# A change to a kernel

A Trainium2 kernel in raw Bass. Each change is traced through the code before it is run; then its result is given, and at the end why.

## The inputs

From the reference program:

~~~python
D_MODEL = 1024
BATCH = 1
SEQ = 512
DEPTH = 1
DEC_BATCH = 1
DEC_SEQ = 1024
PAST_LEN = 128
D_RWKV = 512
RWKV_HEAD = 64
RWKV_HEADS = D_RWKV // RWKV_HEAD
W_LORA = 32
A_LORA = 32
G_LORA = 96
GN_EPS = 64e-5
C_CONV = 512
CONV_W = 31
LN_EPS = 1e-5
N_BRANCHES = 2
N_EXPERTS = 16
D_FF_EXPERT = 1024
CAPACITY_FACTOR = 2
RMS_EPS = 1e-6
RWKV_COLS = 3 * D_RWKV + 2 * W_LORA + 2 * A_LORA + G_LORA
IN_COLS = RWKV_COLS + 2 * C_CONV + N_BRANCHES * D_MODEL
kernel_name = "hybrid_rwkv7_conformer_ec_moe_encoder"
_drawn_inputs = setup_inputs
def setup_inputs(seed: int = 0) -> dict:
    key = jax.random.key(seed)
    ks = jax.random.split(key, 32)
    L, D, E, F = DEPTH, D_MODEL, N_EXPERTS, D_FF_EXPERT
    f32 = jnp.float32
    nrm = lambda k, shape, s: jax.random.normal(k, shape, f32) * s
    return {
        "x_prompt": nrm(ks[0], (BATCH, SEQ, D), 1.0),
        "x_sample": nrm(ks[1], (DEC_BATCH, DEC_SEQ, D), 1.0),
        "norm_mix": 1.0 + nrm(ks[2], (L, D), 0.05),
        "w_in": nrm(ks[3], (L, D, IN_COLS), D ** -0.5),
        "shift_mu_prev": jax.random.uniform(ks[4], (L, RWKV_COLS), f32, 0.0, 0.5),
        "shift_mu_next": jax.random.uniform(ks[5], (L, RWKV_COLS), f32, 0.0, 0.5),
        "decay_w0": jax.random.uniform(ks[6], (L, 2, D_RWKV), f32, -5.0, -1.0),
        "decay_up": nrm(ks[7], (L, 2, W_LORA, D_RWKV), 0.1),
        "iclr_a0": nrm(ks[8], (L, 2, D_RWKV), 0.1),
        "iclr_up": nrm(ks[9], (L, 2, A_LORA, D_RWKV), 0.1),
        "gate_up": nrm(ks[10], (L, G_LORA, D_RWKV), G_LORA ** -0.5),
        "k_k": 0.85 + nrm(ks[11], (L, D_RWKV), 0.05),
        "k_a": 1.0 + nrm(ks[12], (L, D_RWKV), 0.05),
        "r_k": nrm(ks[13], (L, RWKV_HEADS, RWKV_HEAD), 0.1),
        "lnx_w": 1.0 + nrm(ks[14], (L, D_RWKV), 0.05),
        "lnx_b": nrm(ks[15], (L, D_RWKV), 0.02),
        "w_o_rwkv": nrm(ks[16], (L, D_RWKV, D), D_RWKV ** -0.5),
        "dw_kernel": nrm(ks[17], (L, CONV_W, C_CONV), CONV_W ** -0.5),
        "dw_bias": nrm(ks[18], (L, C_CONV), 0.02),
        "conv_ln_w": 1.0 + nrm(ks[19], (L, C_CONV), 0.05),
        "conv_ln_b": nrm(ks[20], (L, C_CONV), 0.02),
        "w_o_conv": nrm(ks[21], (L, C_CONV, D), C_CONV ** -0.5),
        "w_out": nrm(ks[22], (L, D, D), D ** -0.5),
        "norm_ffn": 1.0 + nrm(ks[23], (L, D), 0.05),
        "router_w": nrm(ks[24], (L, D, E), D ** -0.5),
        "router_b": nrm(ks[25], (L, E), 0.01),
        "exp_w_gate": nrm(ks[26], (L, E, D, F), D ** -0.5),
        "exp_w_up": nrm(ks[27], (L, E, D, F), D ** -0.5),
        "exp_w_down": nrm(ks[28], (L, E, F, D), F ** -0.5),
        "norm_final": 1.0 + nrm(ks[29], (D,), 0.05),
    }
def setup_inputs(seed=0):
    import zlib
    import numpy as np
    out = dict(_drawn_inputs(seed))
    spreads = {}
    factors = {'decay_up': 4.592,
     'iclr_a0': 3.725,
     'k_k': 3.644,
     'k_a': 2.898,
     'lnx_w': 3.434,
     'lnx_b': 7.835,
     'dw_bias': 4.051,
     'conv_ln_b': 5.72,
     'router_b': 25.484,
     'conv_ln_w': 3.485,
     'norm_ffn': 2.703}
    for name, (base, spread) in spreads.items():
        noise = np.random.default_rng([zlib.crc32(name.encode()), seed]).standard_normal(out[name].shape)
        drawn = base * np.exp(spread * noise) if base else spread * noise
        out[name] = __import__('jax').numpy.asarray(drawn.astype(out[name].dtype))
    for name, factor in factors.items():
        out[name] = (out[name] * factor).astype(out[name].dtype)
    return out
~~~

## The kernel

This version passes the check below. Parts that the changes do not touch are left out, as marked.

~~~python
import numpy as np
import concourse.bass as bass
from concourse import mybir
from contextlib import ExitStack
F32 = mybir.dt.float32
U32 = mybir.dt.uint32
F32R = mybir.dt.float32r
ALU = mybir.AluOpType
ACT = mybir.ActivationFunctionType
AXIS = mybir.AxisListType
P = 128
D = 1024
KD = D // P
T_PROMPT, T_SAMPLE = 512, 1024
T = T_PROMPT + T_SAMPLE
BLK = 512
NB = T // BLK
DR = 512
HEADS, HD = 8, 64
HP = DR // P
# ... lines 21 to 23 left out
CC = 512
CT = CC // P
# ... lines 26 to 30 left out
CH = 64
# ... lines 32 to 68 left out
    put("eps", np.tile(np.array([[RMS_EPS, GN_EPS, LN_EPS, 0.0]]), (P, 1)))
    t = np.arange(HD)
    for d in range(2):
        after = t[:, None] > t[None, :] if d == 0 else t[:, None] < t[None, :]
# ... lines 73 to 89 left out
class Chain:
    def __init__(self, eng, sem):
        self.eng, self.sem, self.base, self.n = eng, sem, 0, 0
# ... lines 93 to 97 left out
    def link(self, ins):
        self.count(ins)
        self.wait()
# ... lines 101 to 113 left out
def allocate(nc, ctx, g):
    g.sb = lambda name, shape, dt=F32: ctx.enter_context(nc.sbuf_tensor(name, shape, dt))
    g.banks = ctx.enter_context(nc.psum_tensor("bank", [P, 8 * BLK], F32))
    g.bank = [g.banks[:, i * BLK:(i + 1) * BLK] for i in range(8)]
# ... lines 118 to 127 left out
    g.conv_dram = nc.dram_tensor("conv_dram", (P, CT, T), F32).ap()
# ... lines 129 to 180 left out
def project(nc, a, g):
    with ExitStack() as ctx:
        sb = lambda name, shape, dt=F32: ctx.enter_context(nc.sbuf_tensor(name, shape, dt))
        sem = nc.alloc_semaphore
# ... lines 185 to 215 left out
        squared, halved, summed, logged, rooted, normed = (
            sem(f"p_{n}") for n in ("squared", "halved", "summed", "logged", "rooted", "normed"))
# ... lines 218 to 234 left out
        bank = lambda t, b: g.bank[3 * (t % 2) + b]
# ... lines 236 to 238 left out
        tok = lambda b: slice(b * BLK, (b + 1) * BLK)
# ... lines 240 to 267 left out
        with nc.Block() as block:
# ... lines 269 to 360 left out
                            mm = nc.tensor.matmul(g.bank[6 + b % 2][:], g.c("ones"), square[b][h][:, k, :],
                                                  start=(h == 0 and k == 0), stop=(h == 1 and k == many - 1))
# ... lines 363 to 503 left out
            def _(act):
                def high(t):
                    act.wait_ge(w_in, 16 * (t + 1))
                    if t >= 2:
                        act.wait_ge(projected, t - 1)
                    nc.scalar.activation(w_high[t % 2][:], w[:], ACT.Copy).then_inc(w_high_done, 1)
# ... lines 510 to 514 left out
                def root(b):
                    act.wait_ge(summed, 2 * b + 2)
                    act.wait_ge(normed, KD * b)
                    nc.scalar.activation(inv, g.bank[6 + b % 2][:], ACT.Ln, bias=g.c("eps", 0, 1),
                                         scale=1.0 / D).then_inc(logged, 1)
# ... lines 520 to 582 left out
                def rates(p):
                    hp, b, d = piece(p)
                    for n, (out, free) in enumerate(((f0, l_a), (f1, v_b))):
# ... lines 586 to 589 left out
                        nc.scalar.activation(out, unit_bank(number["rate", p, n])[:], ACT.Sigmoid,
                                             bias=g.v(("decay_w0", "iclr_a0")[n], HP * d + hp)).then_inc(a_rate, 1)
# ... lines 592 to 603 left out
                def bonus(q):
                    hp, b = divmod(q, NB)
                    act.wait_ge(m_bonus, q + 1)
                    nc.scalar.activation(g.bonus[:, 4 * b:4 * b + 4, 2 * hp:2 * hp + 2],
                                         unit_bank(number["bonus", q, 0])[:, 0:8].rearrange("p (n h) -> p n h", h=2),
                                         ACT.Copy).then_inc(a_bonus, 1)
                def stage(unit):
# ... lines 611 to 618 left out
                    nc.scalar.activation(TM[m % 2], unit_bank(number[unit])[:].rearrange("p (n c) -> p n c", n=4),
                                         ACT.Copy).then_inc(a_stage, 1)
                def key_squares(hp):
# ... lines 622 to 625 left out
                    for b in range(NB):
                        nc.scalar.activation((f0, f1, f2)[b], nkk[:, tok(b)], ACT.Square).then_inc(a_square, 1)
                def key_norms(hp):
                    for b in range(NB):
                        f = (f0, f1, f2)[b]
                        act.wait_ge(v_max, NB * hp + b + 1)
                        nc.scalar.activation(f, f, ACT.Ln).then_inc(a_norm, 1)
                    for b in range(NB):
                        f = (f0, f1, f2)[b]
                        act.wait_ge(a_norm, 2 * NB * hp + b + 1)
                        nc.scalar.activation(f, f, ACT.Exp, scale=-0.5).then_inc(a_norm, 1)
# ... lines 637 to 669 left out
            def _(dve):
                ch = Chain(dve, dve_step)
                tt, ts, stt = nc.vector.tensor_tensor, nc.vector.tensor_scalar, nc.vector.scalar_tensor_tensor
                def fold(b):
                    for h in range(2):
                        dve.wait_ge(squared, 2 * b + h + 1)
                        v = square[b][h]
                        tt(v[:, 0:2, :], v[:, 0:2, :], v[:, 2:4, :], ALU.add).then_inc(halved, 1)
# ... lines 678 to 682 left out
                def scale(b, ks):
                    for k in ks:
                        stt(x[b][:, k, :], x[b][:, k, :], g.v("norm_mix", k), inv, ALU.mult, ALU.mult).then_inc(normed, 1)
# ... lines 686 to 690 left out
                for b in range(NB):
                    dve.wait_ge(rooted, b + 1)
# ... lines 693 to 751 left out
                def key_normalise(hp):
                    for b in range(NB):
                        dve.wait_ge(a_norm, 2 * NB * hp + NB + b + 1)
                        stt(nkk[:, tok(b)], nkk[:, tok(b)], -1.0, (f0, f1, f2)[b], ALU.mult, ALU.mult).then_inc(v_nkk, 1)
# ... lines 756 to 762 left out
                def factors(p):
# ... lines 764 to 778 left out
                    if d:
                        ch.link(tt(f4, f4, k_first, ALU.add))
                        stt(f4, f4, g.v("r_k", hp), val[:, tok(b)], ALU.mult, ALU.mult).then_inc(v_w, 1)
# ... lines 782 to 807 left out
def scan(nc, a, g):
# ... lines 809 to 813 left out
    with ExitStack() as ctx:
        sb = lambda name, shape, dt=F32: ctx.enter_context(nc.sbuf_tensor(name, shape, dt))
        sem = nc.alloc_semaphore
# ... lines 817 to 831 left out
        XX = many("xx", [P, HP, 2, CH])
# ... lines 833 to 835 left out
        GH = two("gh", [P, HP, 2 * CH])
        FU = two("fu", [P, HEADS, 2, CH])
        YS = many("ys", [P, HEADS * HD])
# ... lines 839 to 844 stand in the diff
        l_g, x_out = [sem(f"s_l_g{s}") for s in range(2)], [sem(f"s_x_out{s}") for s in range(2)]
# ... lines 846 to 850 left out
        bank = g.bank
        banks = g.banks.rearrange("p (k f) -> p k f", f=BLK)
        t_bank = lambda d: bank[d][:, 0:HP * CH].rearrange("p (h c) -> p h c", c=CH)
        x_bank = lambda d: bank[2 + d].rearrange("p (h x c) -> p h x c", x=2, c=CH)
        EARLY, LATE = (4, 5), (6, 7)
# ... lines 856 to 861 stand in the diff
        def chunk_of(d, i):
            return i if d == 0 else NCH - 1 - i
        def inner(d, i):
            at = i % 2 if d == 0 else 1 - i % 2
            return slice(at * CH, (at + 1) * CH)
# ... lines 867 to 875 left out
        with nc.Block() as block:
            @block.sync
            def _(sp):
# ... lines 879 to 931 left out
                def compact(i):
                    m = i // 2
                    sp.wait_ge(x_out[m % 2], 16 * (m // 2 + 1))
                    for d in DIRS:
                        if i >= 2:
                            sp.wait_ge(p_x[d], i - 1)
                        at = ((i % 2) * 2 + d) * HEADS * BLOCKS
# ... lines 939 to 946 stand in the diff
                diagonal(0)
# ... lines 948 to 988 left out
                        values(i + 1)
# ... lines 990 to 995 stand in the diff
                    s = i % 2
# ... lines 997 to 1002 left out
                    else:
                        pe.wait_ge(a_x[d], i * LEVELS + n)
                        x = XX
# ... lines 1006 to 1110 left out
                def body(i):
# ... lines 1112 to 1133 left out
                    if pre:
                        products_c(i + AHEAD)
# ... lines 1136 to 1145 stand in the diff
                    solve(d, NCH - 1)
                for d in DIRS:
# ... lines 1148 to 1151 left out
            def _(act):
                def copy(out, in_):
                    return nc.scalar.activation(out, in_, ACT.Copy)
                def solved(d, i):
# ... lines 1156 to 1158 left out
                    copy(GH[d][:].rearrange("p h c -> p (h c)"), bank[EARLY[d]][:]).then_inc(a_g[d], 1)
# ... lines 1160 to 1168 left out
                def out(d, i):
# ... lines 1170 to 1172 left out
                    copy(YS[d][i % 2][HD:P, :], bank[LATE[d]][HD:P, :]).then_inc(a_y[d], 1)
                def store(d, i):
                    act.wait_ge(a_y[d], i + 1)
                    rows = slice(chunk_of(d, i) * CH, (chunk_of(d, i) + 1) * CH)
                    act.dma_start(g.y_dram[d, rows, :], YS[d][i % 2][HD:P, :]).then_inc(y_out[d][i % 2], 16)
                def receptance(j):
                    for d in DIRS:
                        featured(act, d, j)
                        if j >= RING:
                            act.wait_ge(v_f[d], j - RING + 1)
# ... lines 1183 to 1191 stand in the diff
                    for d in DIRS:
                        level_x(d, i, 0)
# ... lines 1194 to 1207 left out
            def _(pool):
# ... lines 1209 to 1211 left out
                def invert(m):
# ... lines 1213 to 1218 left out
                    for q in range(BASE - 2, 0, -1):
# ... lines 1220 to 1223 left out
                        ch.link(tt(x[:, 0:q, q + 1:BASE], x[:, 0:q, q + 1:BASE], part, ALU.add))
                    nc.gpsimd.tensor_copy(XB[s][:, :, 0, :], x.rearrange("p r c -> p c r")).then_inc(p_c, 1)
                def expand(d, i):
# ... lines 1227 to 1231 left out
                    tt(X0[d][s][:].rearrange("p h x (b c) -> p (h x) b c", c=BASE),
# ... lines 1233 to 1238 stand in the diff
                invert(1)
# ... lines 1240 to 1245 left out
            def _(dve):
# ... lines 1247 to 1286 left out
                def level_n(d, i, n):
                    dve.wait_ge(m_n[d], i * LEVELS + (n + 1))
                    if n >= 1 or i >= 1:
                        dve.wait_ge(m_x[d], i * LEVELS + n)
# ... lines 1291 to 1296 stand in the diff
                    dve.wait_ge(v_c[d], i + 1)
                    dve.wait_ge(l_k[d][i % 2], 16 * (i // 2 + 1))
                    src = banks[:, LATE[0]:LATE[1] + 1, :].rearrange("p r (h x c) -> p h r x c", x=2, c=CH)
                    for x, add in enumerate((PRE[d][i % 2], PY[d][i % RING])):
                        ins = tt(FU[d][:, :, x, :].rearrange("p (h r) c -> p h r c", r=2), src[:, :, :, x, :],
                                 add[:].rearrange("p (h r) c -> p h r c", r=2), ALU.add)
# ... lines 1303 to 1359 left out
MIX_ORDER = (1, 2, 0)
MIX_TILES = 2 * KD
def mixing(nc, a, g):
    QT = BLK // P
    SLOTS = MIX_TILES * NB
    SEG = 2 * E
    with ExitStack() as ctx:
        sb = lambda name, shape, dt=F32: ctx.enter_context(nc.sbuf_tensor(name, shape, dt))
        sem = nc.alloc_semaphore
# ... lines 1369 to 1371 left out
        m_high, m_low = sb("x_m_high", [P, KD, BLK], F32R), sb("x_m_low", [P, KD, BLK], F32R)
        y_high, y_low = sb("x_y_high", [P, HP, BLK], F32R), sb("x_y_low", [P, HP, BLK], F32R)
        c_high, c_low = sb("x_c_high", [P, CT, BLK], F32R), sb("x_c_low", [P, CT, BLK], F32R)
        xt = sb("x_xt", [P, KD, BLK])
# ... lines 1376 to 1382 stand in the diff
        vt = [sb(f"x_vt{j}", [P, DR]) for j in range(QT)]
# ... lines 1384 to 1387 left out
        sg, gup = sb("x_sg", [GLORA, BLK]), sb("x_gup", [GLORA, DR])
# ... lines 1389 to 1391 left out
        lgt = sb("x_lgt", [E, BLK])
# ... lines 1393 to 1404 left out
        sg_in, gup_in, cv_in, ln_in, c_in = (sem(f"x_{n}") for n in ("sg_in", "gup_in", "cv_in", "ln_in", "c_in"))
# ... lines 1406 to 1409 left out
        p_sum, p_weighed, p_shifted = sem("x_p_sum"), sem("x_p_weighed"), sem("x_p_shifted")
# ... lines 1411 to 1419 stand in the diff
        shifted, exped, weighed, aff_t, filled, picked, picked_t, kept = (
# ... lines 1421 to 1423 left out
        tok = lambda n: slice(MIX_ORDER[n] * BLK, (MIX_ORDER[n] + 1) * BLK)
        rows = lambda n, q: slice(MIX_ORDER[n] * BLK + q * P, MIX_ORDER[n] * BLK + (q + 1) * P)
        cols = lambda q: slice(q * P, (q + 1) * P)
# ... lines 1427 to 1431 left out
        small_bank, turn_bank = g.bank[4], g.bank[6]
        gate_bank = lambda q: g.bank[(5, 7)[q % 2]]
        x_bank = g.banks[:, 5 * BLK:7 * BLK]
# ... lines 1435 to 1441 stand in the diff
            def _(sp):
# ... lines 1443 to 1446 left out
                def load_gates(i):
# ... lines 1448 to 1450 left out
                    sp.dma_start(ga[i % 3][:], gates[0, j, :, tok(n)]).then_inc(g_in[i % 3], 16)
                    sp.dma_start(gb[i % 3][:], gates[1, j, :, tok(n)]).then_inc(g_in[i % 3], 16)
                def load_x0(i):
# ... lines 1454 to 1456 left out
                    sp.dma_start(x0[i % 3][:], a["xT"][:, o, tok(n)]).then_inc(x0_in[i % 3], 16)
                def load_y(n, q):
                    t = QT * n + q
                    if n >= 1:
                        sp.wait_ge(turned, t - QT + 1)
                    sp.dma_start(ya[q][:], g.y_dram[0, rows(n, q), :]).then_inc(y_in[q], 16)
                    sp.dma_start(vt[q][:], g.v_tok[rows(n, q), :]).then_inc(y_in[q], 16)
                def load_yb(n, q):
                    t = QT * n + q
                    if t >= 2:
                        sp.wait_ge(p_sum, t - 1)
                    sp.dma_start(yb[q % 2][:], g.y_dram[1, rows(n, q), :]).then_inc(yb_in[q % 2], 16)
                def load_sg(n):
                    if n >= 1:
                        sp.wait_ge(gate, QT * n)
                    sp.dma_start(sg[:], g.sg_dram[:, tok(n)]).then_inc(sg_in, 16)
                def load_cv(n):
                    if n >= 1:
                        sp.wait_ge(c_split, CT * n)
                    sp.dma_start(cv[:], g.conv_dram[:, :, tok(n)]).then_inc(cv_in, 16)
                def store_x(n, q):
                    sp.wait_ge(x_copied, QT * n + q + 1)
                    sp.dma_start(g.xacc[rows(n, q), :], x_at(n, q)).then_inc(x_stored[q % 2], 16)
# ... lines 1480 to 1492 stand in the diff
                load_yb(0, 2)
                load_yb(0, 3)
# ... lines 1495 to 1527 left out
            def _(pool):
# ... lines 1529 to 1532 left out
                def both(n, q):
# ... lines 1534 to 1536 left out
                    tt(ya[q][:], ya[q][:], yb[q % 2][:], ALU.add).then_inc(p_sum, 1)
                def weigh(n, q):
                    t = QT * n + q
                    pool.wait_ge(normed, t + 1)
                    tt(ya[q][:], ya[q][:], lnw[:], ALU.mult).then_inc(p_weighed, 1)
                    pool.wait_ge(extra, t + 1)
                    tt(vt[q][:], vt[q][:], lnb[:], ALU.add).then_inc(p_shifted, 1)
                def conv_low(n, i):
                    pool.wait_ge(c_high_done, CT * n + i + 1)
                    tt(c_low[:, i, :], cv[:, i, :], c_high[:, i, :].bitcast(F32), ALU.subtract).then_inc(c_split, 1)
# ... lines 1547 to 1556 left out
                pool.dma_start(rw[:], a["router_w"]).then_inc(c_in, 16)
                pool.dma_start(rb[:], a["router_b"].to_broadcast([P, E])).then_inc(c_in, 16)
                pool.dma_start(norm[:], a["norms"][0:1, :].to_broadcast([P, D])).then_inc(c_in, 16)
# ... lines 1560 to 1572 stand in the diff
                for s in range(SLOTS):
                    n, j = divmod(s, MIX_TILES)
# ... lines 1575 to 1581 left out
                pool.wait_ge(c_in, 48)
# ... lines 1583 to 1585 left out
            def _(pe):
                def gate_up(n, q):
# ... lines 1588 to 1594 left out
                    elif n == 1:
                        pe.wait_ge(done, QT * n - 1 + q)
                    nc.tensor.matmul(gate_bank(q)[:], sg[:, cols(q)], gup[:], start=True, stop=True).then_inc(gate, 1)
                def turn(n, q):
# ... lines 1599 to 1602 left out
                    if t >= 1:
                        pe.wait_ge(y_split, t)
# ... lines 1605 to 1632 stand in the diff
                        mm.then_inc(scored, 1)
                def turn_logits(n):
                    pe.wait_ge(lg_copied, n + 1)
# ... lines 1636 to 1674 left out
                def branches(s, n, j):
# ... lines 1676 to 1681 left out
                    for i in range(CT):
                        if j == 0:
                            pe.wait_ge(c_split, CT * n + i + 1)
# ... lines 1685 to 1690 left out
                def out(s, n, o):
# ... lines 1692 to 1696 left out
                    for k in range(KD):
                        if o == 0:
                            pe.wait_ge(m_split, KD * n + k + 1)
# ... lines 1700 to 1709 stand in the diff
                gate_up(0, 3)
                turn(0, 2)
                turn(0, 3)
                for s in range(SLOTS):
                    n, j = divmod(s, MIX_TILES)
                    more, back = n + 1 < NB, n >= 1
                    if j < KD:
# ... lines 1717 to 1719 left out
                        if j < QT and back:
# ... lines 1721 to 1732 stand in the diff
                        if o >= 1:
# ... lines 1734 to 1736 left out
                        if not more and o == KD - 2:
                            turn_picks(1, top, first)
                        if more:
# ... lines 1740 to 1752 left out
            def _(act):
                def high(s):
                    act.wait_ge(w_in[s % 2], 16 * (s // 2 + 1))
                    if s >= 2:
                        act.wait_ge(tiles, s - 1)
                    nc.scalar.activation(w_high[s % 2][:], w[s % 2][:], ACT.Copy).then_inc(w_high_done, 1)
                def mix_high(n, j):
                    i = KD * n + j
                    act.wait_ge(mixed, i + 1)
# ... lines 1762 to 1792 stand in the diff
                    nc.scalar.activation(small[q][:, 2, :], small[q][:, 1, :], ACT.Sqrt, bias=g.c("eps", 1, 1),
                                         scale=1.0 / HD).then_inc(rooted, 1)
                def y_top(n, q):
# ... lines 1796 to 1798 left out
                    nc.scalar.activation(y_high[:, :, cols(q)], turn_bank.rearrange("p (h c) -> p h c", c=P), ACT.Copy)\
                      .then_inc(y_high_done, 1)
                def logits_out(n):
                    act.wait_ge(scored, n + 1)
                    nc.scalar.activation(lgt[:], small_bank[0:E, :], ACT.Copy).then_inc(lg_copied, 1)
                def x_square(n, q):
# ... lines 1805 to 1815 left out
                    nc.scalar.activation(junk[:], bank, ACT.Square, accum_out=rs[:, 0, q:q + 1]).then_inc(x_squared, 1)
                def x_copy(n, q):
# ... lines 1818 to 1822 left out
                    nc.scalar.activation(x[q % 2][:], x_bank, ACT.Copy).then_inc(x_copied, 1)
                def x_root(n, q):
                    act.wait_ge(x_squared, QT * n + q + 1)
                    nc.scalar.activation(rs[:, 1, q:q + 1], rs[:, 0, q:q + 1], ACT.Sqrt, bias=g.c("eps", 0, 1),
                                         scale=1.0 / D).then_inc(x_rooted, 1)
                def exponent(n):
# ... lines 1829 to 1846 stand in the diff
                for q in range(1, QT):
                    y_top(0, q)
                for s in range(SLOTS):
                    n, j = divmod(s, MIX_TILES)
                    more, back = n + 1 < NB, n >= 1
                    if s >= 1 and s + 1 < SLOTS:
                        high(s + 1)
                    if 1 <= j <= KD:
                        mix_high(n, j - 1)
                    if back:
# ... lines 1857 to 1861 left out
                            x_root(n - 1, j - 1)
# ... lines 1863 to 1878 stand in the diff
                            y_top(n + 1, j - 12)
# ... lines 1880 to 1886 left out
            def _(dve):
                ch = Chain(dve, dve_step)
                tt, ts, stt = nc.vector.tensor_tensor, nc.vector.tensor_scalar, nc.vector.scalar_tensor_tensor
                def mix(n, j):
# ... lines 1891 to 1898 left out
                    tt(ga[i % 3][:], ga[i % 3][:], gb[i % 3][:], ALU.add).then_inc(mixed, 1)
# ... lines 1900 to 1903 left out
                def add_x(n, o):
# ... lines 1905 to 1910 left out
                    tt(xt[:, o, :], out_bank(o)[:], x0[i % 3][:], ALU.add).then_inc(x_done, 1)
                def centre(n, q):
                    dve.wait_ge(p_sum, QT * n + q + 1)
                    ch.link(nc.vector.tensor_reduce(small[q][:, 0, :], heads(ya[q]), AXIS.X, ALU.add))
                    stt(heads(ya[q]), each(small[q][:, 0, :]), -1.0 / HD, heads(ya[q]), ALU.mult, ALU.add)\
                        .then_inc(centred, 1)
                def variance(n, q):
                    dve.wait_ge(squared, QT * n + q + 1)
                    nc.vector.tensor_reduce(small[q][:, 1, :], heads(sq[q]), AXIS.X, ALU.add).then_inc(summed, 1)
                def normalise(n, q):
# ... lines 1921 to 1923 left out
                    dve.wait_ge(rooted, t + 1)
                    ch.link(nc.vector.reciprocal(small[q][:, 3, :], small[q][:, 2, :]))
                    tt(heads(ya[q]), heads(ya[q]), each(small[q][:, 3, :]), ALU.mult).then_inc(normed, 1)
                def finish(n, q):
# ... lines 1928 to 1930 left out
                    ch.link(tt(ya[q][:], ya[q][:], vt[q][:], ALU.add))
                    dve.wait_ge(gate, t + 1)
                    tt(ya[q][:], gate_bank(q)[:], ya[q][:], ALU.mult).then_inc(done, 1)
                def y_rest(n, q):
# ... lines 1935 to 1950 stand in the diff
                def x_copy(n, q):
# ... lines 1952 to 1956 left out
                def x_invert(n, q):
                    dve.wait_ge(x_rooted, QT * n + q + 1)
                    nc.vector.reciprocal(rs[:, 2, q:q + 1], rs[:, 1, q:q + 1]).then_inc(inverted, 1)
                    dve.wait_ge(inverted, QT * n + q + 1)
                def x_norm(n, q):
                    t = QT * n + q
                    dve.wait_ge(x_copied, t + 1)
                    stt(h[q % 2][:], x[q % 2][:], rs[:, 2, q:q + 1], norm[:], ALU.mult, ALU.mult).then_inc(h_done, 1)
# ... lines 1965 to 1992 left out
                def join(best, where, first, pick, rest, diff, here, far, width):
# ... lines 1994 to 1998 left out
                    ch.link(nc.vector.tensor_copy(rest[here, :], first[far, :]))
                    ch.link(stt(diff[here, :], rest[here, back], float(width), first[here, :], ALU.add, ALU.subtract))
                    ch.link(tt(diff[here, :], diff[here, :], pick[here, :], ALU.mult))
                    stt(first[here, :], rest[here, back], float(width), diff[here, :], ALU.add, ALU.subtract)\
                        .then_inc(picked, 1)
                def keep(n):
                    dve.wait_ge(picked_t, 2 - n)
                    r = slice(0, CAP[n])
                    nc.vector.tensor_copy(g.gate[r, n, :], score_bank[r, 0:E])
# ... lines 2008 to 2020 stand in the diff
                finish(0, 0)
# ... lines 2022 to 2033 left out
                dve.wait_ge(c_in, 48)
# ... lines 2035 to 2038 left out
                for s in range(SLOTS):
                    n, j = divmod(s, MIX_TILES)
                    more, back = n + 1 < NB, n >= 1
# ... lines 2042 to 2049 left out
                    if back:
# ... lines 2051 to 2055 left out
                        if j == 5:
                            weights(n - 1)
# ... lines 2058 to 2069 stand in the diff
                        if 0 <= at < QT:
                            centre(n + 1, at)
# ... lines 2072 to 2075 left out
                        if at in (1, 2):
                            for i in range(2):
                                conv_low(n + 1, 2 * (at - 1) + i)
# ... lines 2079 to 2103 left out
def experts(nc, a, g):
    SLOTS = CAP[0] + CAP[1]
    UNITS, RING = 12, 6
    with ExitStack() as ctx:
        sb = lambda name, shape, dt=F32: ctx.enter_context(nc.sbuf_tensor(name, shape, dt))
        sem = nc.alloc_semaphore
# ... lines 2110 to 2113 left out
        xt = sb("e_xt", [P, KD, 2, SLOTS], F32R)
# ... lines 2115 to 2127 left out
        up_done, copied, summed, silu_done, hid_done, hid_high_done, hid_split = (
            sem(f"e_{n}") for n in ("up_done", "copied", "summed", "silu_done", "hid_done", "hid_high_done", "hid_split"))
# ... lines 2130 to 2138 left out
        squared, rooted, inverted, normed = (sem(f"e_{n}") for n in ("squared", "rooted", "inverted", "normed"))
# ... lines 2140 to 2143 left out
        with nc.Block() as block:
            @block.sync
            def _(sp):
# ... lines 2147 to 2158 left out
                for t in range(NT):
                    sp.wait_ge(normed, t + 1)
# ... lines 2161 to 2164 left out
            def _(pool):
# ... lines 2166 to 2171 left out
                def add(e):
                    apart(pool, g, scaled, 4 * e + 4)
                    for n in range(2):
                        pool.indirect_dma_start(g.xacc, bass.IndirectOffsetOnAxis(ap=put[n][:], axis=0), ye[n][:],
                                                None, compute_op=ALU.add).then_inc(added, 16)
# ... lines 2177 to 2270 left out
            def _(act):
                def weights_high(e, n):
# ... lines 2273 to 2279 left out
                    nc.scalar.activation(w_high[n % RING][:], w[n % RING][:], ACT.Copy).then_inc(w_high_done, 1)
                def hidden_high(e, f):
                    act.wait_ge(hid_done, e * FT + (f + 1))
                    nc.scalar.activation(hid_parts[:, f, 0:SLOTS], hid[f % 2][:], ACT.Copy).then_inc(hid_high_done, 1)
                def tokens_high(e, q):
                    act.wait_ge(turned, e * 4 + (q + 1))
                    nc.scalar.activation(xt[:, 2 * q:2 * q + 2, 0, :],
                                         g.bank[4 + q][:, 0:2 * SLOTS].rearrange("p (k c) -> p k c", k=2),
                                         ACT.Copy).then_inc(x_high, 1)
# ... lines 2289 to 2295 left out
                def square(t):
                    act.wait_ge(x_in[t], 16)
                    if t:
                        act.wait_ge(squared, t)
                    nc.scalar.activation(junk[:], x_out[t], ACT.Square, accum_out=stats[:, t, 0:1]).then_inc(squared, 1)
                def root(lo, hi):
                    act.wait_ge(squared, hi)
                    nc.scalar.activation(stats[:, lo:hi, 1], stats[:, lo:hi, 0], ACT.Sqrt, bias=g.c("eps", 0, 1),
                                         scale=1.0 / D).then_inc(rooted, 1)
                def row_root(n):
# ... lines 2306 to 2310 left out
                    nc.scalar.activation(stats[r, t, 1:2], stats[r, t, 0:1], ACT.Sqrt, bias=g.c("eps", 0, 1, rows=r),
                                         scale=1.0 / D).then_inc(row_rooted, 1)
# ... lines 2313 to 2359 left out
            def _(dve):
# ... lines 2361 to 2382 left out
                def scale(e):
# ... lines 2384 to 2556 left out
~~~

## The check

Each version is built for the chip and then run in the instruction-level simulator with its race detector on. The run must end, and the outputs must be finite and agree with the reference within bounds. A version can fail by a data race, a semaphore race, a deadlock, NaN or inf, wrong values, a read of memory that it has not written, or a refusal by the build. The simulator fills memory that was never written with NaN and refuses most reads of bytes that still belong to an earlier tile.

## Change 1, to the kernel above

~~~diff
--- before.py
+++ after.py
@@ -839,6 +839,19 @@
         GB = [sb(f"gb{s}", [P, BASE, BASE]) for s in range(2)]
         XB = [sb(f"xb{s}", [P, BASE, 2, BASE]) for s in range(2)]
         outer, outer_v = sb("outer", [P, BASE, BASE]), sb("outer_v", [P, BASE, BASE])
+        cv_own = sb("cv_own", [P, CT, BLK])
+        flat3 = lambda v: v.rearrange("p a b -> p (a b)")
+        flat4 = lambda v: v.rearrange("p a b c -> p (a b c)")
+        CV = [[cv_own[:, i, :] for i in range(CT)],
+              [YS[i // 2][i % 2][:] for i in range(CT)],
+              [flat4(FU[i // 2][:])[:, (i % 2) * BLK:(i % 2 + 1) * BLK] for i in range(CT)]]
+        CSQ = [flat3(GH[i][:]) for i in range(2)]
+        c_mu, c_inv = flat4(XX[0][1][:]), flat4(XX[1][1][:])
+        c_in = [sem(f"s_c_in{n}") for n in range(NB)]
+        c_sum, c_mean, c_centred, c_squared, c_var, c_logged, c_rooted, c_normed, c_silu, c_out = (
+            sem(f"s_c_{n}") for n in ("sum", "mean", "centred", "squared", "var", "logged", "rooted", "normed", "silu",
+                                      "out"))
+        c_pieces = (1, CT, 2)
         mask_in, decayed = sem("s_mask_in"), sem("s_decayed")
         l_f, l_t, l_k, l_v, l_x, y_out = (sems4(n) for n in ("l_f", "l_t", "l_k", "l_v", "l_x", "y_out"))
         g_out = sems4("g_out")
@@ -856,6 +869,7 @@
         FILL = [EARLY, (0, 1), (2, 3)]
         def pair_of(j, part):
             return FILL[(3 * j + part) % 3] if j < AHEAD else EARLY
+        tok = lambda n: slice(n * BLK, (n + 1) * BLK)
         def mk(name, at=0, n=None):
             base, full = CON[name]
             return masks[:, base - N_CON + at:base - N_CON + at + (full if n is None else n)]
@@ -939,8 +953,22 @@
                         src = g.x_dram[m, at:at + HEADS * BLOCKS, :]
                         sp.dma_start(XC[d][i % 2][:].rearrange("p h x c -> p h (x c)"),
                                      src.rearrange("(h k) (p e) -> (k p) h e", h=HP, p=BASE)).then_inc(l_x[d][i % 2], 16)
+                def convolved(n):
+                    of = g.conv_dram[:, :, tok(n)]
+                    if n == 0:
+                        sp.dma_start(cv_own[:], of).then_inc(c_in[n], 16)
+                    elif n == 1:
+                        for i in range(CT):
+                            sp.dma_start(CV[n][i], of[:, i, :]).then_inc(c_in[n], 16)
+                    else:
+                        for j in range(2):
+                            sp.dma_start(flat4(FU[j][:]).rearrange("p (i t) -> p i t", i=2), of[:, 2 * j:2 * j + 2, :])\
+                              .then_inc(c_in[n], 16)
                 features(0)
+                convolved(0)
                 features(1)
+                convolved(1)
+                convolved(2)
                 for i in range(2):
                     for d in DIRS:
                         lower(d, i)
@@ -990,6 +1018,7 @@
                 for d in DIRS:
                     for s in range(2):
                         sp.wait_ge(y_out[d][s], 16 * NCH // 2)
+                sp.wait_ge(c_out, 16 * sum(c_pieces))
             @block.tensor
             def _(pe):
                 def level_n(d, i, n):
@@ -1136,10 +1165,28 @@
                     if post:
                         state(1, i - 1)
                 pe.wait_ge(g.s_const, 32)
+                def conv_sum(n):
+                    pe.wait_ge(c_in[n], 16 * c_pieces[n])
+                    if n >= 1:
+                        pe.wait_ge(c_mean, n)
+                    for i in range(CT):
+                        mm = nc.tensor.matmul(bank[LATE[0]][:], g.c("ones"), CV[n][i], start=(i == 0), stop=(i == CT - 1))
+                    mm.then_inc(c_sum, 1)
+                def conv_var(n):
+                    if n >= 1:
+                        pe.wait_ge(c_logged, n)
+                    for i in range(CT):
+                        pe.wait_ge(c_squared, CT * n + i + 1)
+                        nc.tensor.matmul(bank[LATE[1]][:], g.c("ones"), CSQ[i % 2], start=(i == 0), stop=(i == CT - 1))\
+                          .then_inc(c_var, 1)
                 for j in range(AHEAD):
                     for d in DIRS:
                         products(d, j)
                     products_c(j)
+                    if j < NB:
+                        conv_sum(j)
+                    if j >= 1:
+                        conv_var(j - 1)
                 for i in range(NCH):
                     body(i)
                 for d in DIRS:
@@ -1183,9 +1230,53 @@
                         for par, r in enumerate(ROWS):
                             ins = copy(PY[d][j % RING][0:HD, par::2, :], AR[d][j // 2 % 2][r, :, 1, inner(d, j)])
                         ins.then_inc(a_r[d], 1)
+                def conv_mean(n):
+                    act.wait_ge(c_sum, n + 1)
+                    act.wait_ge(c_centred, CT * n)
+                    nc.scalar.activation(c_mu, bank[LATE[0]][:], ACT.Copy, scale=-1.0 / CC).then_inc(c_mean, 1)
+                def conv_squares(n):
+                    for i in range(CT):
+                        act.wait_ge(c_centred, CT * n + i + 1)
+                        if CT * n + i >= 2:
+                            act.wait_ge(c_var, CT * n + i - 1)
+                        nc.scalar.activation(CSQ[i % 2], CV[n][i], ACT.Square).then_inc(c_squared, 1)
+                def conv_root(n):
+                    act.wait_ge(c_var, CT * n + CT)
+                    act.wait_ge(c_normed, CT * n)
+                    nc.scalar.activation(c_inv, bank[LATE[1]][:], ACT.Ln, bias=g.c("eps", 2, 1), scale=1.0 / CC)\
+                      .then_inc(c_logged, 1)
+                    act.wait_ge(c_logged, n + 1)
+                    nc.scalar.activation(c_inv, c_inv, ACT.Exp, scale=-0.5).then_inc(c_rooted, 1)
+                def conv_silu(n):
+                    for i in range(CT):
+                        act.wait_ge(c_normed, CT * n + i + 1)
+                        nc.scalar.activation(CV[n][i], CV[n][i], ACT.Silu, bias=g.v("conv_ln_b", i),
+                                             scale=g.v("conv_ln_w", i)).then_inc(c_silu, 1)
+                def conv_store(n):
+                    act.wait_ge(c_silu, CT * n + CT)
+                    of = g.conv_dram[:, :, tok(n)]
+                    if n == 0:
+                        act.dma_start(of, cv_own[:]).then_inc(c_out, 16)
+                    elif n == 1:
+                        for i in range(CT):
+                            act.dma_start(of[:, i, :], CV[n][i]).then_inc(c_out, 16)
+                    else:
+                        for j in range(2):
+                            act.dma_start(of[:, 2 * j:2 * j + 2, :], flat4(FU[j][:]).rearrange("p (i t) -> p i t", i=2))\
+                               .then_inc(c_out, 16)
                 for j in range(AHEAD):
                     receptance(j)
+                    if j >= 1:
+                        conv_root(j - 1)
+                    if j < NB:
+                        conv_mean(j)
+                        conv_squares(j)
+                for n in range(NB):
+                    conv_silu(n)
+                    conv_store(n)
                 for i in range(NCH):
+                    if i == 1:
+                        act.wait_ge(c_out, 16 * sum(c_pieces))
                     if i >= 1:
                         for d in DIRS:
                             solved(d, i - 1)
@@ -1233,6 +1324,19 @@
                        XC[d][s][:].rearrange("p h x c -> p (h x) c").unsqueeze(2).to_broadcast([P, 2 * HP, BLOCKS, BASE]),
                        own, ALU.mult).then_inc(p_x[d], 1)
                 pool.wait_ge(mask_in, 16)
+                def conv_centre(n):
+                    pool.wait_ge(c_mean, n + 1)
+                    for i in range(CT):
+                        tt(CV[n][i], CV[n][i], c_mu, ALU.add).then_inc(c_centred, 1)
+                def conv_scale(n):
+                    pool.wait_ge(c_rooted, n + 1)
+                    for i in range(CT):
+                        tt(CV[n][i], CV[n][i], c_inv, ALU.mult).then_inc(c_normed, 1)
+                conv_centre(0)
+                for n in range(1, NB):
+                    conv_scale(n - 1)
+                    conv_centre(n)
+                conv_scale(NB - 1)
                 for i in range(2):
                     for d in DIRS:
                         expand(d, i)
@@ -1291,6 +1395,8 @@
                     tt(T1[d][:], t_bank(d), ident, ALU.add).then_inc(v_t[d], 1)
                 def summed(d, i):
                     dve.wait_ge(m_f[d], i + 1)
+                    if i == 0:
+                        dve.wait_ge(c_out, 16 * sum(c_pieces))
                     if i >= 1:
                         dve.wait_ge(m_s[d], i)
                     dve.wait_ge(a_r[d], i + 1)
@@ -1376,7 +1482,7 @@
         ga = [sb(f"x_ga{j}", [P, BLK]) for j in range(3)]
         gb = [sb(f"x_gb{j}", [P, BLK]) for j in range(3)]
         x0 = [sb(f"x_x0{j}", [P, BLK]) for j in range(3)]
-        cv, cinv = sb("x_cv", [P, CT, BLK]), sb("x_cinv", [P, BLK])
+        cv = sb("x_cv", [P, CT, BLK])
         sq = [sb(f"x_sq{i}", [P, BLK]) for i in range(CT)]
         ya = [sb(f"x_ya{j}", [P, DR]) for j in range(QT)]
         yb = [sb(f"x_yb{j}", [P, DR]) for j in range(2)]
@@ -1411,9 +1517,7 @@
         centred, squared, summed, rooted, normed, extra, done, gate, turned, y_high_done, y_split = (
             sem(f"x_{n}") for n in ("centred", "squared", "summed", "rooted", "normed", "extra", "done", "gate",
                                     "turned", "y_high_done", "y_split"))
-        c_mean, c_centred, c_squared, c_var, c_rooted, c_normed, c_silu, c_high_done, c_split = (
-            sem(f"x_c_{n}") for n in ("mean", "centred", "squared", "var", "rooted", "normed", "silu", "high_done",
-                                      "split"))
+        c_high_done, c_split = sem("x_c_high_done"), sem("x_c_split")
         scored, lg_copied, lg_turned, x_turned, x_squared, x_copied, x_summed, x_rooted, h_done = (
             sem(f"x_{n}") for n in ("scored", "lg_copied", "lg_turned", "x_turned", "x_squared", "x_copied",
                                     "x_summed", "x_rooted", "h_done"))
@@ -1435,7 +1539,6 @@
         score_bank = g.bank[7]
         spare = cv[:].rearrange("p i t -> p (i t)")
         x_at = lambda n, q: x[q % 2][:] if n < NB - 1 or q < 2 else spare[:, (q - 2) * D:(q - 1) * D]
-        conv_sq = lambda n, i: sq[i][:] if n else xt[:, i, :]
         end_bank = lambda q: (x_bank, g.banks[:, 0:2 * BLK])[q % 2]
         with nc.Block() as block:
             @block.sync
@@ -1480,13 +1583,13 @@
                 def store_h(n, q):
                     sp.wait_ge(h_done, QT * n + q + 1)
                     sp.dma_start(g.h2[rows(n, q), :], h[q % 2][:]).then_inc(h_stored[q % 2], 16)
-                load_cv(0)
                 load_y(0, 0)
                 load_yb(0, 0)
+                load_y(0, 1)
+                load_yb(0, 1)
+                load_cv(0)
                 load_sg(0)
                 sp.dma_start(gup[:], a["gate_up"]).then_inc(gup_in, 16)
-                load_y(0, 1)
-                load_yb(0, 1)
                 load_y(0, 2)
                 load_w(0)
                 load_y(0, 3)
@@ -1560,13 +1663,15 @@
                 both(0, 0)
                 both(0, 1)
                 pool.wait_ge(ln_in, 32)
+                for i in range(2):
+                    conv_low(0, i)
                 weigh(0, 0)
                 both(0, 2)
                 weigh(0, 1)
                 low(0)
                 both(0, 3)
                 weigh(0, 2)
-                for i in range(CT):
+                for i in range(2, CT):
                     conv_low(0, i)
                 weigh(0, 3)
                 low(1)
@@ -1605,28 +1710,11 @@
                     for hp in range(HP):
                         mm = nc.tensor.transpose(turn_bank[:, cols(hp)], ya[q][:, cols(hp)], g.c("ident"))
                     mm.then_inc(turned, 1)
-                def mean(n):
-                    pe.wait_ge(cv_in, 16 * (n + 1))
-                    if n >= 2:
-                        pe.wait_ge(lg_copied, n - 1)
-                    elif n == 1:
-                        pe.wait_ge(c_rooted, 1)
-                    for i in range(CT):
-                        mm = nc.tensor.matmul(small_bank[:], g.c("ones"), cv[:, i, :], start=(i == 0),
-                                              stop=(i == CT - 1))
-                    mm.then_inc(c_mean, 1)
-                def var(n):
-                    pe.wait_ge(c_centred, CT * (n + 1))
-                    for i in range(CT):
-                        pe.wait_ge(c_squared, CT * n + i + 1)
-                        mm = nc.tensor.matmul(small_bank[:], g.c("ones"), conv_sq(n, i), start=(i == 0), stop=(i == CT - 1))
-                    mm.then_inc(c_var, 1)
                 def logits(n, k):
                     pe.wait_ge(x_done, KD * n + k + 1)
                     if k == 0:
-                        pe.wait_ge(c_rooted, min(n + 2, NB))
-                        if n == NB - 1:
-                            pe.wait_ge(lg_copied, NB - 1)
+                        if n >= 1:
+                            pe.wait_ge(lg_copied, n)
                     mm = nc.tensor.matmul(small_bank[0:E, :], rw[:, k, :], xt[:, k, :], start=(k == 0),
                                           stop=(k == KD - 1))
                     if k == KD - 1:
@@ -1700,10 +1788,8 @@
                         mm = product(out_bank(o), s, k, m_high, m_low, k == 0, k == KD - 1, k)
                     mm.then_inc(tiles, 1)
                 pe.wait_ge(g.s_const, 32)
-                mean(0)
                 gate_up(0, 0)
                 gate_up(0, 1)
-                var(0)
                 turn(0, 0)
                 gate_up(0, 2)
                 turn(0, 1)
@@ -1721,12 +1807,8 @@
                             turn_x(n - 1, j)
                         if j == 1 and back:
                             turn_logits(n - 1)
-                        if j == 2 and more:
-                            mean(n + 1)
                         if j == 6 and back:
                             turn_aff(n - 1)
-                        if j == 4 and more:
-                            var(n + 1)
                     else:
                         o = j - KD
                         out(s, n, o)
@@ -1762,31 +1844,16 @@
                     if n >= 1 and j == 0:
                         act.wait_ge(tiles, MIX_TILES * n)
                     nc.scalar.activation(m_high[:, j, :], ga[i % 3][:], ACT.Copy).then_inc(m_high_done, 1)
-                def conv_squares(n):
-                    for i in range(CT):
-                        act.wait_ge(c_centred, CT * n + i + 1)
-                        if n >= 1:
-                            act.wait_ge(summed, QT * n)
-                        nc.scalar.activation(conv_sq(n, i), cv[:, i, :], ACT.Square).then_inc(c_squared, 1)
-                def conv_root(n):
-                    act.wait_ge(c_var, n + 1)
-                    nc.scalar.activation(cinv[:], small_bank[:], ACT.Sqrt, bias=g.c("eps", 2, 1), scale=1.0 / CC)\
-                      .then_inc(c_rooted, 1)
-                def conv_silu(n):
-                    for i in range(CT):
-                        act.wait_ge(c_normed, CT * n + i + 1)
-                        nc.scalar.activation(cv[:, i, :], cv[:, i, :], ACT.Silu, bias=g.v("conv_ln_b", i),
-                                             scale=g.v("conv_ln_w", i)).then_inc(c_silu, 1)
                 def conv_high(n):
                     if n >= 1:
                         act.wait_ge(tiles, MIX_TILES * (n - 1) + KD)
                     for i in range(CT):
-                        act.wait_ge(c_silu, CT * n + i + 1)
+                        act.wait_ge(cv_in, 16 * (n + 1))
                         nc.scalar.activation(c_high[:, i, :], cv[:, i, :], ACT.Copy).then_inc(c_high_done, 1)
                 def square(n, q):
                     act.wait_ge(centred, QT * n + q + 1)
                     if n >= 1:
-                        act.wait_ge(c_var, n + 1)
+                        act.wait_ge(summed, QT * (n - 1) + q + 1)
                     nc.scalar.activation(sq[q][:], ya[q][:], ACT.Square).then_inc(squared, 1)
                 def root(n, q):
                     act.wait_ge(summed, QT * n + q + 1)
@@ -1829,18 +1896,15 @@
                     act.wait_ge(shifted, n + 1)
                     nc.scalar.activation(lg[:], lg[:], ACT.Exp).then_inc(exped, 1)
                 act.wait_ge(g.s_const, 32)
-                conv_squares(0)
                 square(0, 0)
+                conv_high(0)
                 square(0, 1)
                 root(0, 0)
-                conv_root(0)
+                high(0)
                 root(0, 1)
                 square(0, 2)
-                conv_silu(0)
-                high(0)
                 root(0, 2)
                 square(0, 3)
-                conv_high(0)
                 root(0, 3)
                 y_top(0, 0)
                 high(1)
@@ -1863,16 +1927,10 @@
                         if j == 5:
                             exponent(n - 1)
                     if more:
-                        if j == 3:
-                            conv_squares(n + 1)
-                        if j == 5:
-                            conv_root(n + 1)
                         if KD + 1 <= j < KD + 1 + QT:
                             root(n + 1, j - KD - 1)
                         if KD <= j < KD + QT:
                             square(n + 1, j - KD)
-                        if j == 7:
-                            conv_silu(n + 1)
                         if j == KD + 1:
                             conv_high(n + 1)
                         if 12 <= j < 12 + QT:
@@ -1935,16 +1993,6 @@
                     dve.wait_ge(y_high_done, QT * n + q + 1)
                     tt(y_low[:, :, cols(q)], turn_bank.rearrange("p (h c) -> p h c", c=P),
                        y_high[:, :, cols(q)].bitcast(F32), ALU.subtract).then_inc(y_split, 1)
-                def conv_centre(n):
-                    dve.wait_ge(c_mean, n + 1)
-                    for i in range(CT):
-                        stt(cv[:, i, :], small_bank[:], -1.0 / CC, cv[:, i, :], ALU.mult, ALU.add).then_inc(c_centred, 1)
-                def conv_invert(n):
-                    dve.wait_ge(c_rooted, n + 1)
-                    ch.link(nc.vector.reciprocal(cinv[:], cinv[:]))
-                def conv_normalise(n):
-                    for i in range(CT):
-                        tt(cv[:, i, :], cv[:, i, :], cinv[:], ALU.mult).then_inc(c_normed, 1)
                 def conv_low(n, i):
                     dve.wait_ge(c_high_done, CT * n + i + 1)
                     tt(c_low[:, i, :], cv[:, i, :], c_high[:, i, :].bitcast(F32), ALU.subtract).then_inc(c_split, 1)
@@ -2008,13 +2056,10 @@
                     ts(g.index[r, n, :], score_bank[r, E:2 * E], float(T_PROMPT * n), None, ALU.add).then_inc(kept, 1)
                 pairs, lead, tail = slice(0, 48), slice(0, E), slice(SEG, SEG + E)
                 dve.wait_ge(g.s_const, 32)
-                conv_centre(0)
                 centre(0, 0)
                 centre(0, 1)
                 variance(0, 0)
                 normalise(0, 0)
-                conv_invert(0)
-                conv_normalise(0)
                 variance(0, 1)
                 normalise(0, 1)
                 centre(0, 2)
@@ -2058,12 +2103,6 @@
                         if j == 7:
                             fill(n - 1)
                     if more:
-                        if j == 3:
-                            conv_centre(n + 1)
-                        if j == 5:
-                            conv_invert(n + 1)
-                        if j == 6:
-                            conv_normalise(n + 1)
                         at = j - KD
                         if 1 <= at <= QT:
                             variance(n + 1, at - 1)
~~~

### Trace

1. Hunks in order.
- Scan setup: adds `cv_own` (8 KiB per partition), views over YS, FU, GH, `XX[0][1]` and `XX[1][1]`, semaphores `c_in[0..2]` and ten `c_*`, and `c_pieces`. Adds `tok`.
- Scan sync: adds `convolved(0..2)` loads and an end wait on `c_out`.
- Scan tensor: adds `conv_sum` (bank 6) and `conv_var` (bank 7).
- Scan scalar: adds mean, squares, root, silu, store and a `c_out` wait at i == 1.
- Scan gpsimd: adds centre and scale, before `expand`.
- Scan vector: adds a `c_out` wait in `summed` at i == 0.
- Mixing: removes `cinv`, seven semaphores, `conv_sq` and the whole convolution norm. `conv_high` now waits on `cv_in`, `square` on `summed`, `logits` on `lg_copied`. Prologues are reordered.

2. Shapes. XX is [P, 4, 2, 64] = 512 columns, GH is [P, 4, 128] = 512, YS is 512, FU is [P, 8, 2, 64] = 1024. With CT = 4, `CV[1]` takes the four YS tiles and `CV[2]` the halves of two FU tiles. All are F32 by default. Every view fits.

3. Load counts. n = 0 gives one DMA, n = 1 four, n = 2 two, matching `c_pieces = (1, CT, 2)`. Each n has its own semaphore and only the full 16, 64 or 32 is awaited. The Trainium skill's DMA page says only the full count means the data landed; this holds here. Stores use the same seven pieces, and every `c_out` wait asks for 16 * 7 = 112, the full total.

4. Is there a range problem in the prologue? `conv_var(j - 1)` and `conv_root(j - 1)` run for j = 1..AHEAD-1 without an upper guard, so they need AHEAD - 1 = NB = 3, that is AHEAD = 4. The constant is on a left-out line. No printed line contradicts 4.

5. Hang check, with AHEAD = 4. PE: sum0; sum1, var0; sum2, var1; var2. ACT: mean0, squares0; root0, mean1, squares1; root1, mean2, squares2; root2, silu and store. Pool: centre0; scale0, centre1; scale1, centre2; scale2.
- `squares(0)`, i = 2 waits `c_var` >= 1, from `conv_var(0)` at PE j = 1. Before it PE needs `c_mean` >= 1, already given by `mean0`. `receptance(1)` lies behind on ACT, but what it writes (PY) is shown read in `summed`; no printed prologue line on PE waits `a_r`.
- `squares(1)`, i = 2 waits `c_var` >= 5, from `conv_var(1)`, whose predecessor `conv_sum(2)` needs `c_mean` >= 2, issued before `squares(1)`. `conv_var(1)` needs `c_logged` >= 1, from `root0`.
- `centre(1)` follows `scale(0)`, which needs `c_rooted` >= 1, from `root0`, issued before `mean1`.
- `root2` needs `c_var` >= 12 and `c_normed` >= 8, both available at j = 3. The chain drains.

6. Data order within it. A square with index m = 4n + i uses slot i % 2 and waits `c_var` >= m - 1, so matmul m - 2 is finished. `c_mu` is rewritten after `c_centred` >= 4n; `c_inv` after `c_normed` >= 4n, and its in-place Exp waits `c_logged`. Pool scaling waits `c_rooted`, which follows all `c_var`, hence all squares' reads. The wait chain also orders Pool's centre before its scale. Silu waits each `c_normed`; stores wait `c_silu` >= 4n + 4. Each link has its wait.

7. Banks. `FILL = [EARLY, (0, 1), (2, 3)]` keeps the prologue pairs off banks 6 and 7. Bank 6 is rewritten after `c_mean` >= n, bank 7 after `c_logged` >= n, so no matmul meets an ACT read, as the Trainium skill's PSUM page demands by bank. Can a later body write bank 7 while `root2` reads it? The main chain needs `a_x`, whose ACT instructions come behind silu's wait on `c_normed` = 12, which itself requires `c_rooted` = 3. The exact solve lines are left out; `pe.wait_ge(a_x[d], ...)` supports the order.

8. Borrowed buffers handed back. ACT's `level_x` first writes `XX[d][1]` at i = 1, behind the `c_out` wait. Are `c_mu` and `c_inv` still being read? ACT has already waited `c_centred` = 12 and `c_normed` = 12, so Pool is finished. GH is written by `solved`, first at i = 1; YS by `out`, whose call is left out but needs a solved chunk. At i = 1 ACT has waited for all stores. FU is written by `summed`, which waits `c_out` at i = 0. DRAM reads in mixing follow `sp.wait_ge(c_out, ...)` before the block ends.

9. First reads. `convolved` reads `conv_dram` earlier than before, at the scan's start. Its writer and the wait on its stores are left out. The constants `eps` index 2 and `conv_ln_*` are persistent: ACT already read `eps` in `project`, and mixing read both after the scan.

10. Mixing, removed waits. `logits(n)` used `c_rooted` to protect bank 4; the remaining reader shown is `logits_out(n-1)`, and `lg_copied` >= n covers it for n = 1 and n = 2. At n = 0 the block boundary precedes it. `square(n, q)` overwrites `sq[q]`, last read by `variance(n-1, q)`; `summed` >= 4(n-1) + q + 1 names exactly that reduction. For n = 1, q = 0 that is 1; for n = 2, q = 3 it is 8.

11. `cv` in mixing: `conv_high(n)` waits `cv_in` >= 16(n+1). `load_cv(n)` waits `c_split` >= 4n, and each split waits the matching `c_high_done`, so only one load is in flight. `c_split` gets Pool's four at n = 0, then DVE's; the next load separates them.

12. Mixing prologue. Pool: both 0, both 1, two `conv_low`, then `weigh(0,0)`. ACT `square(0,0)` needs p_sum 1, then `conv_high(0)` needs only the load; `square(0,1)` needs p_sum 2, given before Pool blocks. `root(0,0)` feeds normed 1 for `weigh`. SP's `load_yb(0,2)` waits p_sum >= 1. ACT `high(0)` waits `load_w(0)`, whose visible predecessors do not block on it. `square(0,2)` waits for `both(0,2)`, which comes after `weigh(0,0)`; `root(0,0)` is ahead of it. No cycle appears.

13. Space: scan gains 8 KiB, whose total cannot be formed; mixing loses 2 KiB. Semaphores rise by 13 and fall by 7, a net 6, and their total is hidden too. Operands are legal: Pool touches only SBUF.

14. Weighing. No printed line yields a fault. The riskiest access is reuse of FU and YS while stores may be in flight; `dve.wait_ge(c_out, 16 * sum(c_pieces))` and ACT's like wait at i == 1 close it. Hidden AHEAD, scan space and the `conv_dram` writer leave some doubt. The forecast is that the version will pass.

Verdict before the run: it passes the check (chance of passing: 80 in 100).

### Result

The version passed the check. It also gave the right result on a Trainium2 chip.

## Why change 1 passed

A near version deadlocked:

~~~text
DeadlockException: Deadlock detected!
simulate(): machine quiescent with 45 timeline(s) still parked — deadlock:
  core 0 I-12740: parked on SemWait { wait: SyncWait { sync_type: semaphore, id: 112, ant_name: Some("s_c_normed"), wait_mode: sem_ge_imm, wait_value: Some(4), wait_reg: None }, receive_overhead_ns: 8 }
  core 0 I-13609: parked on SemWait { wait: SyncWait { sync_type: semaphore, id: 111, ant_name: Some("s_c_rooted"), wait_mode: sem_ge_imm, wait_value: Some(1), wait_reg: None }, receive_overhead_ns: 35 }
[cut]
~~~

From that version to this one:

~~~diff
--- before.py
+++ after.py
@@ -1233,5 +1233,5 @@
                 def conv_mean(n):
                     act.wait_ge(c_sum, n + 1)
-                    act.wait_ge(c_normed, CT * n)
+                    act.wait_ge(c_centred, CT * n)
                     nc.scalar.activation(c_mu, bank[LATE[0]][:], ACT.Copy, scale=-1.0 / CC).then_inc(c_mean, 1)
                 def conv_squares(n):
@@ -1267,9 +1267,9 @@
                 for j in range(AHEAD):
                     receptance(j)
+                    if j >= 1:
+                        conv_root(j - 1)
                     if j < NB:
                         conv_mean(j)
                         conv_squares(j)
-                    if j >= 1:
-                        conv_root(j - 1)
                 for n in range(NB):
                     conv_silu(n)
~~~

The scalar queue could most easily have stopped at j = 1. Pool runs `conv_scale(n - 1)` before `conv_centre(n)`, so batch 1 cannot be centred until `c_rooted` reaches 1, and only `conv_root(0)` raises it. This version places `conv_root(j - 1)` ahead of `conv_mean(j)` and `conv_squares(j)`. `conv_root(0)` needs `c_var` = 4 from `conv_var(0)`, which needs `c_mean` = 1 for the `conv_sum(1)` ahead of it and the squares of batch 0, which the scalar queue issues before `conv_root(0)`. No wait leads back.

The near version issued `conv_mean(1)` first, with `act.wait_ge(c_normed, CT * n)`, that is 4. The message shows I-12740 parked on `s_c_normed` >= 4 and I-13609 on `s_c_rooted` >= 1, which only Pool's `conv_scale(0)` waits for. The other waits for `c_normed` = 4, in `conv_root(1)` and `conv_silu(0)`, stand behind `conv_root(0)`, so the first is the wait in `conv_mean(1)`. The one instruction that could free Pool sat behind the parked scalar wait.

The rule comes from the code: each engine's instruction stream meets its waits in order. Of the two edits the move decides. With `c_centred` alone, `conv_squares(1)` would wait for `c_centred` >= 5 behind the same `conv_scale(0)`; with the move alone, `c_normed` = 4 could still be met (neither was run). `c_centred` remains the exact guard, since `conv_centre` is the only reader of `c_mu`.

The trace in hindsight. The forecast was right. Step 5 decided it: it traced `root0` before `mean1` and "`centre(1)` follows `scale(0)`, which needs `c_rooted` >= 1", the order whose reverse stopped the near version. The recounts hold: `c_var` waits of 1 and 5, 112 for `c_out`, `summed` waits of 1 and 8, a net 6 semaphores.

Steps 2 (element types), 4 (AHEAD = 4), 5 and 7 (the products and solve lines), 8 (the call of `out`), 9 and 13 rested partly on left-out lines. The pass settles AHEAD: a smaller value would leave `c_rooted` short of the 3 that `conv_scale(2)` waits for, and a larger one would make `conv_var(3)` wait for `c_squared` = 13, which is beyond the 12 increments. Space and the hidden orderings held in this run. Step 14 ranked buffer reuse as riskiest; the near run points at step 5's queue order.

To carry over. When a staged computation is spread over several engines' queues, check for each wait in a loop trip that the increment it needs does not depend on an instruction placed later in that same queue, following the other engine's order of stages. Moving a wait to the buffer's true last reader does not remove such a circle if a later wait in the trip still closes it.
